# A change to a kernel

A Trainium2 kernel in raw Bass for eight cores. Each change is traced through the code before it is run; then its result is given, and at the end why.

## The inputs

From the reference program:

~~~python
D_MODEL = 1024
BATCH = 4
SEQ = 4096
DEPTH = 1
N_MEM = 256
CONV_WIDTH = D_MODEL
CONV_K = 3
POOL_WINDOWS = (2, 4, 8, 16)
POOL_GROUPS = len(POOL_WINDOWS)
POOL_WIDTH = D_MODEL
POOL_GROUP_DIM = POOL_WIDTH // POOL_GROUPS
X_HEADS = 4
X_HEAD_DIM = D_MODEL // X_HEADS
X_WIDTH = X_HEADS * X_HEAD_DIM
N_BRANCH = 3
D_FF = ((8 * D_MODEL // 3 + 255) // 256) * 256
EPS = 1e-6
IN_SPLITS = (CONV_WIDTH, CONV_WIDTH, CONV_WIDTH, POOL_WIDTH, X_WIDTH, D_MODEL, D_MODEL, D_MODEL)
D_IN = sum(IN_SPLITS)
kernel_name = "hybrid_gated_conv_pool_memxattn_block"
def setup_inputs(seed: int = 0) -> dict:
    key = jax.random.key(seed)
    ks = jax.random.split(key, 20)
    f32 = jnp.float32
    L = DEPTH
    def nrm(k, shape, fan_in):
        return jax.random.normal(k, shape, f32) * (fan_in ** -0.5)
    def gain(k, shape):
        return 1.0 + 0.05 * jax.random.normal(k, shape, f32)
    return {
        "x": jax.random.normal(ks[0], (BATCH, SEQ, D_MODEL), f32),
        "mem": jax.random.normal(ks[1], (BATCH, N_MEM, D_MODEL), f32),
        "norm_mix": gain(ks[2], (L, D_MODEL)),
        "w_in": nrm(ks[3], (L, D_MODEL, D_IN), D_MODEL),
        "conv_w": nrm(ks[4], (L, CONV_K, CONV_WIDTH), CONV_K),
        "w_conv_out": nrm(ks[5], (L, CONV_WIDTH, D_MODEL), CONV_WIDTH),
        "w_pool": nrm(ks[6], (L, POOL_GROUPS, POOL_GROUP_DIM, POOL_GROUP_DIM), POOL_GROUP_DIM),
        "pool_scale": gain(ks[7], (L, POOL_WIDTH)),
        "norm_mem": gain(ks[8], (L, D_MODEL)),
        "w_kv": nrm(ks[9], (L, D_MODEL, 2 * X_WIDTH), D_MODEL),
        "w_xattn_out": nrm(ks[10], (L, X_WIDTH, D_MODEL), X_WIDTH),
        "w_out": nrm(ks[11], (L, D_MODEL, D_MODEL), D_MODEL),
        "norm_ffn": gain(ks[12], (L, D_MODEL)),
        "w_gate": nrm(ks[13], (L, D_MODEL, D_FF), D_MODEL),
        "w_up": nrm(ks[14], (L, D_MODEL, D_FF), D_MODEL),
        "w_down": nrm(ks[15], (L, D_FF, D_MODEL), D_FF),
        "norm_final": gain(ks[16], (D_MODEL,)),
    }
~~~

## The kernel

This version passes the check below. Parts that the changes do not touch are left out, as marked.

~~~python
import numpy as np
import concourse.bass as bass
import concourse.mybir as mybir
from concourse.bass_utils import run_bass_kernel_spmd
F32 = mybir.dt.float32
BF16 = mybir.dt.bfloat16
AF = mybir.ActivationFunctionType
ALU = mybir.AluOpType
AX = mybir.AxisListType
P = 128
D = 1024
KC = 8
# ... lines 13 to 18 left out
NT = TM // P
# ... lines 20 to 32 left out
XS = ("S1", "S2", "S3")
# ... lines 34 to 49 left out
    def at(self, *step):
        sem, value = self.known["over"][step] if self.known else ("counting", 1)
        return self.handle(sem), value
class Engine:
    def __init__(self, engine):
        self.engine, self.passed = engine, {}
    def wait_ge(self, sem, value):
        if self.passed.get(sem.name, 0) < value:
            self.passed[sem.name] = value
            self.engine.wait_ge(sem, value)
# ... lines 60 to 76 left out
    place, before, holder = {}, {}, {}
# ... lines 78 to 141 left out
def emit(nc, known):
    steps = Steps(nc, known)
    done, dma, at = steps.done, steps.dma, steps.at
# ... lines 145 to 169 left out
    ring = sb("ring", (P, RING, SW), BF16)
# ... lines 171 to 208 left out
    def part(product, n):
# ... lines 210 to 226 left out
    def st(norm, which, n=1, rows=P):
# ... lines 228 to 252 left out
    h_sums = {"S1": atoms(40, 2), "S2": atoms(42, 2), "S3": wx[1], "S4": wx[0]}
    pair_sets = {"C": ((1, C_A), (1, U_A)), "X": ((1, G_X), None), "A": ((1, G_A), (1, G_P))}
    def pair_slots(q, g):
        return tuple(("PC", 1, g) if p is None else ("in",) + p + (g,) for p in pair_sets[q])
    def pair_sum(q, j, n):
        k = ("T1", "T2", "T3", "T4").index(n)
        if q == "C":
# ... lines 260 to 263 left out
    def pair_kept(q):
        return T[4][:, 0:TM] if q == "C" else xb(3)
    def pair_odd_tile(q, j):
        if q == "C":
# ... lines 268 to 282 left out
    def tensor(engine):
# ... lines 284 to 309 left out
        def first_c(j, k):
            off, n = FIRST[k]
            o = PS[:, (3 * j + k) * 512:(3 * j + k) * 512 + n]
            room(("C", 0, j, k), 1, 3 * j + k)
            pe.wait_ge(*at("loaded", ("in", 0, C_A, 0)))
            for i in ((0, 1, 2, 3), (4, 5, 6), (7, 8))[k]:
                pe.wait_ge(*at("h", 0, i))
            matmuls([(o, lw(("in", 0, C_A, 0), kc, j * P), h_view(0, kc, off - HALO, n), kc == 0, kc == KC - 1)
                     for kc in range(KC)]).then_inc(
                *done("conv_ps", ("C", 0, j, k), *([("used", ("in", 0, C_A, 0))] if (j, k) == (1, 2) else [])))
# ... lines 320 to 325 left out
        def project(kind, hf, j, slot, sem, history=False):
            pe.wait_ge(*at("loaded", slot))
# ... lines 328 to 334 left out
        def kv(v):
            for hlf in range(2):
# ... lines 337 to 339 left out
                for g in range(2):
                    pe.wait_ge(*at("loaded", ("kv", 4 * v + 2 * hlf + g)))
# ... lines 342 to 345 left out
        def a_fold():
            for n in range(8):
# ... lines 348 to 350 left out
                pe.wait_ge(*at("loaded", ("qT", h)))
# ... lines 352 to 355 left out
        def fold(g, which, hlf):
            slot = ("pT", g) if which == 0 else ("xo", g)
            b = room(("fold", g, which, hlf), 2)
            pe.wait_ge(*at("loaded", slot))
# ... lines 360 to 368 left out
                    if which == 0:
                        l, r = rg(slot, c2 * D + kc * P, c2 * D + (kc + 1) * P), wpool[:, g, c2, :]
                    else:
                        h, mc = kc // 2, kc % 2
                        l = vT[:, 2 * h + c2, mc * P:(mc + 1) * P]
                        r = rg(slot, (2 * h + c2) * 256, (2 * h + c2 + 1) * 256)
                    mms.append((o, l, r, c2 == 0, c2 == 1))
            matmuls(mms).then_inc(*done("fold_ps", ("fold", g, which, hlf), *([("used", slot)] if hlf else [])))
        def score(hf, i):
            b = room(("score", hf, i), 2)
            if hf == 0:
                pe.wait_ge(*at("A", 6))
                pe.wait_ge(*at("A", 7))
            else:
                pe.wait_ge(*at("A back"))
                pe.wait_ge(*at("h", 1, i))
            matmuls([(bank(b + hp), h_view(hf, kc, i * P, P), V_A[hf][:, kc, hp * 512:(hp + 1) * 512],
                      kc == 0, kc == KC - 1) for kc in range(KC) for hp in range(2)]).then_inc(
                *done("score_ps", ("score", hf, i)))
        def merge_chunk(hf, j):
            g = j // 2
            project("Ga", hf, j, ("in", hf, G_A, g), "merge_ps")
            pe.wait_ge(*at("loaded", ("co", hf, g)))
            pe.wait_ge(*at("z", hf, 7))
            over_tokens(("co", hf, j), ("co", hf, g), j % 2, lambda kc, a, n: zT[:, kc, a:a + n], False).then_inc(
                *done("merge_ps", ("co", hf, j), *([("used", ("co", hf, g))] if j % 2 else [])))
            project("PC", hf, j, ("PC", hf, g), "merge_ps", hf == 0)
            project("Gp", hf, j, ("in", hf, G_P, g), "merge_ps")
            project("Gx", hf, j, ("in", hf, G_X, g), "merge_ps")
            pe.wait_ge(*at("loaded", ("VO", hf, g)))
            for i in range(NT):
                pe.wait_ge(*at("pt", hf, i))
            over_tokens(("VO", hf, j), ("VO", hf, g), j % 2, lambda kc, a, n: V_PT[hf][:, kc, a:a + n], False).then_inc(
                *done("merge_ps", ("VO", hf, j), *([("used", ("VO", hf, g))] if j % 2 else [])))
        def pair_product(q, name, j, bk, w, x, first, *used):
            ins = None
            for k in range(4):
                ins = engine.matmul(bank(bk), w(k), x(k), start=first and k == 0, stop=k == 3, skip_group_check=True)
            ins.then_inc(*done("pair_ps", (q + name, j), *used))
        def pair_plain(slot, kh, j):
            return lambda k: lw(slot, kh * 4 + k, j % 2 * P)
        def pair_summed(q, j, n):
            return lambda k: pair_sum(q, j, n)[:, k * P:(k + 1) * P]
        def h_plain(tk, kh):
# ... lines 413 to 442 stand in the diff
            pair_begin("X", j)
            pair_middle("X", j)
            pair_begin("A", j)
            pair_end("X", j)
            pair_middle("A", j)
            pe.wait_ge(*at("loaded", ("co", 1, g)))
            pe.wait_ge(*at("z", 1, 7))
            over_tokens(("co", 1, j), ("co", 1, g), j % 2, lambda kc, a, n: zT[:, kc, a:a + n], False).then_inc(
                *done("merge_ps", ("co", 1, j), *([("used", ("co", 1, g))] if j % 2 else [])))
            pair_end("A", j)
            pe.wait_ge(*at("loaded", ("VO", 1, g)))
            for i in range(NT):
                pe.wait_ge(*at("pt", 1, i))
            over_tokens(("VO", 1, j), ("VO", 1, g), j % 2, lambda kc, a, n: V_PT[1][:, kc, a:a + n], False).then_inc(
                *done("merge_ps", ("VO", 1, j), *([("used", ("VO", 1, g))] if j % 2 else [])))
        def o_tile(hf, i):
            b = room(("o", hf, i), 2, 6 if hf else None)
            for q in range(4):
                pe.wait_ge(*at("loaded", ("wo", hf, q)))
            pe.wait_ge(*at("merged", hf, 7))
            matmuls([(bank(b + nb), V_M[hf][:, kc, i * P:(i + 1) * P],
                      rg(("wo", hf, nb * 2 + kc // 4), (kc % 4) * 512, (kc % 4 + 1) * 512), kc == 0, kc == KC - 1)
                     for nb in range(2) for kc in range(KC)]).then_inc(
                *done("o_ps", ("o", hf, i), *([("used", ("wo", hf, q)) for q in range(4)] if i == NT - 1 else [])))
        def product(name, hf, c, bk, w, x, first, *used):
            ins = None
            for k in range(4):
                ins = engine.matmul(bank(bk), w(k), x(k), start=first and k == 0, stop=k == 3, skip_group_check=True)
            ins.then_inc(*done("gu_ps", (name, hf, c), *used))
        def x_plain(tk, kh):
            return lambda k: HA[:, kh * 4 + k, TOK0 + tk * 512:TOK0 + (tk + 1) * 512]
        def last_product(hf, c):
            pe.wait_ge(*at("up 2", hf, c))
            product("P4", hf, c, banks.base[("guC", hf, c)], lambda k: wx[c % 2][:, 1024 + k * P:1024 + (k + 1) * P],
                    x_plain(1, 1), False)
        def gate_up(hf, c, between):
            s, e_, b = ("gu", hf, c), wx[c % 2], 3 * (c % 2)
            bA, bC, bY = b, b + 1, b + 2
            def ws(o):
                return lambda k: rg(s, o + k * P, o + (k + 1) * P)
            def we(o):
                return lambda k: e_[:, o + k * P:o + (k + 1) * P]
            def sums(n):
                return lambda k: ring[:, PLACE[("xs", n)], k * 512:(k + 1) * 512]
            room(("guA", hf, c), 1, bA)
            pe.wait_ge(*at("w sums", hf, c))
            pe.wait_ge(*at("x sums", hf, 3))
            product("P1", hf, c, bA, ws(0), x_plain(0, 0), True)
            room(("guY", hf, c), 1, bY)
            product("P5", hf, c, bY, we(0), sums("S1"), True)
# ... lines 493 to 497 left out
            product("P6", hf, c, bC, ws(1024), sums("S2"), False)
# ... lines 499 to 502 left out
            product("P7", hf, c, bC, we(512), sums("S3"), False)
# ... lines 504 to 562 left out
        def conv(hf, j, a=None, b=None, c=None):
            g = j // 2
            project("C", hf, j, ("in", hf, C_A, g), "conv_ps", hf == 0)
# ... lines 566 to 592 left out
        for j in range(8):
            pair_begin("C", j)
            pair_middle("C", j)
# ... lines 596 to 599 left out
            if j != 3:
                pair_end("C", j)
# ... lines 602 to 604 left out
            if j == 3:
                pair_end("C", j)
# ... lines 607 to 612 left out
        for hf in range(2):
# ... lines 614 to 620 left out
    def scalar(engine):
# ... lines 622 to 649 left out
        for j in range(2):
            act.wait_ge(*at("gain", 1) if j == 0 else at("a root", 8))
            for k, (off, n) in enumerate(FIRST):
                act.wait_ge(*at("C", 0, j, k))
                fn(ca_of(j)[:, off:off + n], part(("C", 0, j, k), n), AF.Copy).then_inc(
                    *done("conv_act", ("C kept", 0, j) if k == 2 else ("C part", j, k), ("emptied", ("C", 0, j, k))))
# ... lines 656 to 662 left out
        def keep_c(hf, j):
            act.wait_ge(*at("C", hf, j))
# ... lines 665 to 668 left out
            fn(like(ca_of(j)[:, lo_of(hf):TH], hf), projected(("C", hf, j), hf), AF.Copy).then_inc(
                *done("conv_act", ("C kept", hf, j), ("emptied", ("C", hf, j))))
        def tap0(hf, j):
            act.wait_ge(*at("CU", hf, j))
            act.wait_ge(*at("small"))
            if j >= 1:
                act.wait_ge(*at("z", hf, j - 1))
            engine.mul(out=T[2][:, 0:TM], in_=T[1][:, HALO - 2:HALO - 2 + TM], mul=cw(j, 0)).then_inc(
                *done("conv_act", ("tap 0", hf, j)))
# ... lines 678 to 685 left out
        for j in range(2):
            tap0(0, j)
# ... lines 688 to 698 left out
        def softmax(hf, i):
            ex, c = T[5 + i % 2], (i % 4) * 12
            act.wait_ge(*at("maximum", hf, i))
            if i >= 2:
                act.wait_ge(*at("probabilities", hf, i - 2))
            elif hf == 1:
                act.wait_ge(*(at("CU", 1, 3) if i else at("CP4", 3)))
            else:
                act.wait_ge(*at("a normed", 0))
            for h in range(4):
                ins = fn(ex[:, h * 256:(h + 1) * 256], quarter(("score", hf, i), h), AF.Exp, bias=sm[:, c + h:c + h + 1],
                         scale=1.0, accum_out=sm[:, c + 4 + h:c + 5 + h])
            ins.then_inc(*done("exp_act", ("exp", hf, i), ("emptied", ("score", hf, i))))
# ... lines 712 to 721 left out
        for j in range(2, 8):
            keep_c(0, j)
            if j >= 4:
                if j >= 6:
                    fold0(0, j - 6)
                softmax(0, 2 * (j - 4))
            tap0(0, j)
            keep_b(j)
            if j >= 4:
                softmax(0, 2 * (j - 4) + 1)
# ... lines 732 to 770 left out
                *done("gate_act", ("up", hf, j), ("emptied", ("PC", hf, j))))
            if hf == 0:
                act.wait_ge(*at("up", hf, j))
                fn(ust[:, j, :], T[4][:, TH - 16:TH], AF.Copy).then_inc(*done("gate_act", ("up stash", j)))
            if j >= 1:
                act.wait_ge(*at("P gated", hf, j - 1))
            else:
                act.wait_ge(*at("z", hf, 7))
            gate("Gp", hf, j, 1)
            if j >= 1:
                act.wait_ge(*at("merged", hf, j - 1))
            gate("Gx", hf, j, 2)
            if hf == 0 and j in (0, 2, 4):
                fold0(j // 2 + 1, 0)
                fold0(j // 2 + 1, 1)
        for j in range(8):
            merge_chunk(0, j)
        def norm2(user, name, src):
            act.wait_ge(*at(*hb_last(user)))
            fn(hbt(user)[:, :], src, AF.Square, accum_out=st(name, 0)).then_inc(*done("norm_act", ("squared",) + name))
            act.wait_ge(*at("squared", *name))
            root(name).then_inc(*done("norm_act", ("root",) + name))
        def o_norm(i):
            act.wait_ge(*at("x1", 0, i))
            norm2(("c", 0, i), ("o", i), xb(i))
        def pair_keep(q, j):
            b = banks.base[(q + " even", j)]
            act.wait_ge(*at(q + "P1", j))
            for old in sorted(banks.old[(q + " seeded", j)], key=str):
                act.wait_ge(*at("emptied", old))
            fn(bank(b + 1), bank(b), AF.Copy).then_inc(*done("pair_act", (q + "P1 copied", j)))
            act.wait_ge(*at(q + "P5", j))
            if q == "C":
                act.wait_ge(*(at("C odd 2", j - 1) if j else at("pooled", 0, 7)))
            elif q == "A":
                act.wait_ge(*at("X odd 2", j))
            elif j >= 1:
                act.wait_ge(*at("A odd 2", j - 1))
            else:
                act.wait_ge(*at("x1 stored", 0, NT - 1))
                act.wait_ge(*at("normed", "o", NT - 1))
            fn(pair_kept(q)[:, L], bank(b + 2), AF.Copy).then_inc(*done("pair_act", (q + "P5 kept", j)))
        def pair_keep_2(q, j):
            act.wait_ge(*at(q + "P6", j))
# ... lines 815 to 822 stand in the diff
            else:
                act.wait_ge(*at("merged", 0, 7))
# ... lines 825 to 830 stand in the diff
            tap0(1, j)
# ... lines 832 to 841 stand in the diff
                *done("gate_act", ("G" + q.lower() + " gate", 1, j), ("emptied", (q + " even", j)),
                      ("emptied", (q + " seeded", j))))
# ... lines 844 to 849 stand in the diff
                act.wait_ge(*at("merged", 0, 7))
            act.wait_ge(*at("up stash", j))
            fn(T[4][:, HALO - 16:HALO], ust[:, j, :], AF.Copy).then_inc(*done("gate_act", ("history", j)))
            pair_keep("A", j)
            if j >= 1:
                act.wait_ge(*at("merged", 1, j - 1))
            else:
                act.wait_ge(*at("z", 1, 7))
            pair_gate("X", j, 2)
            pair_keep_2("A", j)
            act.wait_ge(*at("A odd 1", j))
            act.wait_ge(*at("A odd 2", j))
            fn(T[1][:, 0:TM], T[1][:, 0:TM], AF.Sigmoid).then_inc(*done("gate_act", ("Gp gate", 1, j)))
            if j >= 1:
                act.wait_ge(*at("A merged", 1, j - 1))
            else:
                act.wait_ge(*at("CU", 1, 6))
            pair_gate("A", j, 0)
        for j in range(8):
            merge_pairs(j)
        def silu(hf, c):
            out = T[roles(hf, c)[2]]
            act.wait_ge(*at("P2", hf, c))
            act.wait_ge(*at("P4", hf, c))
            if c >= 2:
                act.wait_ge(*at("act", hf, c - 2))
            elif hf == 0:
                act.wait_ge(*at("merged", 1, 7))
            else:
                act.wait_ge(*at("y squared", 0, NT - 1) if c == 0 else at("out", 0, 6))
            fn(out[:, 0:TM], of(("guA", hf, c)), AF.Silu).then_inc(
                *done("ffn_act", ("silu", hf, c), ("emptied", ("guA", hf, c)), ("emptied", ("guC", hf, c))))
        def last_norm_squares(hf, i, src):
            act.wait_ge(*at("y", hf, i))
            fn(T[i % 2][:, 0:D], src, AF.Square, accum_out=st(("y", hf, i), 0)).then_inc(
                *done("norm_act", ("y squared", hf, i)))
            act.wait_ge(*at("y squared", hf, i))
            root(("y", hf, i)).then_inc(*done("norm_act", ("y root", hf, i)))
        def y_tile(hf, i):
            return T[TMP_OF[("y", hf, i)]][:, 0:D]
        def gate_up(hf, c):
            kept = T[roles(hf, c)[0]]
            act.wait_ge(*at("P1", hf, c))
            for old in sorted(banks.old[("guC", hf, c)], key=str):
# ... lines 894 to 917 left out
        def last_tile():
            q, i = TMP_OF[("y", 1, NT - 1)], NT - 1
            c = STAT[("y", 1, i)]
            for k, (c0, n) in enumerate(LASTB):
                act.wait_ge(*at("y part", k))
                fn(T[1][:, c0:c0 + n], T[q][:, c0:c0 + n], AF.Square, accum_out=stat[:, c + k:c + k + 1]).then_inc(
                    *done("norm_act", ("y part squared", k)))
            act.wait_ge(*at("y mean 2"))
            act.wait_ge(*at("y part squared", 2))
# ... lines 927 to 947 left out
    def vector(engine):
# ... lines 949 to 973 left out
            engine.tensor_copy(out=gBs[0][:, nb * 512:(nb + 1) * 512], in_=bank(banks.base[("gain", nb)])).then_inc(
                *done("take_dve", ("first gain", nb), ("emptied", ("gain", nb))))
        engine.memset(T[4][:, 0:512], 0.5).then_inc(*done("take_dve", ("warm data",)))
        dve.wait_ge(*at("first gain", 1))
        a_norm(0)
        a_norm(1)
        a_take(0)
        a_norm(2)
        a_take(1)
        a_norm(3)
        a_take(3)
        a_norm(4)
        a_norm(5)
        a_norm(6)
        a_take(4)
        a_take(5)
        a_norm(7)
        a_norm(8)
        for mt in range(2):
            dve.wait_ge(*at("mem root", mt))
            engine.reciprocal(out=st(("mem", mt), 2), in_=st(("mem", mt), 1)).then_inc(*done("norm_dve", ("mem rstd", mt)))
            dve.wait_ge(*at("mem rstd", mt))
            dve.wait_ge(*at("second gain"))
            scaled(hbt(("tpm", mt))[:, :], xb(2 + mt), ("mem", mt), 1).then_inc(*done("norm_dve", ("mem normed", mt)))
        def c_times_u(hf, j):
            lo = lo_of(hf)
            if j >= 1:
                dve.wait_ge(*at("z", hf, j - 1))
            elif hf == 0:
                dve.wait_ge(*at("gain", 1))
            else:
                dve.wait_ge(*at("merged", 0, 7))
            if hf == 1:
                engine.tensor_copy(out=T[1][:, HALO - 2:HALO], in_=pst[:, j, :]).then_inc(*done("conv_dve", ("CU before", j)))
            dve.wait_ge(*at("C kept", hf, j))
            if hf == 0:
                dve.wait_ge(*at("U", 0, j))
                tt(like(T[1][:, lo:TH], 0), thirds(("U", 0, j)), like(ca_of(j)[:, lo:TH], 0), ALU.mult).then_inc(
                    *done("conv_dve", ("CU", 0, j), ("emptied", ("U", 0, j))))
            else:
                dve.wait_ge(*at("C odd 1", j))
                dve.wait_ge(*at("C odd 2", j))
                tt(T[1][:, HALO:TH], pair_odd_tile("C", j), ca_of(j)[:, HALO:TH], ALU.mult).then_inc(
                    *done("conv_dve", ("CU", 1, j)))
# ... lines 1018 to 1023 stand in the diff
                                            in1=T[2][:, 0:TM], op0=ALU.mult, op1=ALU.add).then_inc(
                    *done("conv_dve", ("tap", k, hf, j)))
                dve.wait_ge(*at("tap", k, hf, j))
        def times_b(hf, j):
            if hf == 0:
                dve.wait_ge(*at("B kept", j))
                tt(zT[:, j, :], T[4][:, 0:TM], T[2][:, 0:TM], ALU.mult).then_inc(*done("conv_dve", ("z", 0, j)))
            else:
                dve.wait_ge(*at("B", 1, j))
                if j == 0:
                    dve.wait_ge(*at("co", 0, 7))
                tt(zT[:, j, :], of(("B", 1, j)), T[2][:, 0:TM], ALU.mult).then_inc(
# ... lines 1036 to 1041 stand in the diff
                engine.tensor_copy(out=memT[:, :, P:2 * P],
                                   in_=bank(banks.base[("tpm", 1)]).bitcast(BF16).rearrange("p (k t) -> p k t", k=8)).then_inc(
                    *done("take_dve", ("memT", 1), ("emptied", ("tpm", 1))))
        def maximum(hf, i):
            c = (i % 4) * 12
            dve.wait_ge(*at("score", hf, i))
            if i >= 4:
                dve.wait_ge(*at("exp", hf, i - 4))
            engine.tensor_reduce(out=sm[:, c:c + 4], in_=of(("score", hf, i)).rearrange("p (h m) -> p h m", h=4),
                                 axis=AX.X, op=ALU.max, negate=True).then_inc(*done("soft_dve", ("maximum", hf, i)))
        def probabilities(hf, i):
            c, ex, user = (i % 4) * 12, T[5 + i % 2], ("pt", hf, i)
            dve.wait_ge(*at("exp", hf, i))
            engine.reciprocal(out=sm[:, c + 8:c + 12], in_=sm[:, c + 4:c + 8]).then_inc(*done("soft_dve", ("1/sum", hf, i)))
            dve.wait_ge(*at("1/sum", hf, i))
            dve.wait_ge(*at(*hb_last(user)))
            tt(hbt(user).rearrange("p (h m) -> p h m", h=4), ex[:, 0:D].rearrange("p (h m) -> p h m", h=4),
               sm[:, c + 8:c + 12].unsqueeze(2).broadcast_to((P, 4, 256)), ALU.mult).then_inc(
                *done("soft_dve", ("probabilities", hf, i)))
        def fold1(g, which):
            slot = (("PC", "VO")[which], 0, g)
            dve.wait_ge(*at("fold", g, which, 1))
            if BEFORE[slot]:
                dve.wait_ge(*at("used", BEFORE[slot]))
                if BEFORE[slot][0] in ("PC", "VO"):
                    dve.wait_ge(*at("stored", BEFORE[slot]))
            dve.wait_ge(*at("folded 0", g, which))
            engine.tensor_copy(out=rg(slot, 1024, 2048), in_=of(("fold", g, which, 1))).then_inc(
                *done("take_dve", ("loaded", slot), ("emptied", ("fold", g, which, 1))))
        for j in range(2, 8):
            if j >= 4:
                k = 2 * (j - 4)
                if j >= 6:
                    fold1(0, j - 6)
                if k:
# ... lines 1077 to 1082 stand in the diff
                maximum(0, k + 1)
            if j == 2:
                for n in range(1, 8, 2):
                    dve.wait_ge(*at("afold", n))
                    engine.tensor_scalar(out=mT[:, 4:8, (n // 2) * 256:(n // 2 + 1) * 256],
                                         in0=of(("afold", n)).rearrange("p (k m) -> p k m", k=4),
                                         scalar1=1.0 / 16.0, scalar2=None, op0=ALU.mult).then_inc(
                        *done("take_dve", ("A", n), ("emptied", ("afold", n))))
        def h_sum(part):
            c = slice(part * 256, part * 256 + 256)
            x11, x12, x21, x22 = [h_block(tk, kh)[:, :, c] for tk in range(2) for kh in range(2)]
            out = {m: h_sums[m].rearrange("p (k t) -> p k t", k=4)[:, :, c] for m in h_sums}
            for i in (2 * part, 2 * part + 1, 2 * part + 4, 2 * part + 5):
                dve.wait_ge(*at("h", 1, i))
            for which in range(2):
                dve.wait_ge(*at("fold", 3, which, 1))
            tt(out["S1"], x21, x22, ALU.add).then_inc(*done("sum_dve", ("h S1", part)))
            tt(out["S3"], x11, x21, ALU.subtract).then_inc(*done("sum_dve", ("h S3", part)))
            dve.wait_ge(*at("h S1", part))
            tt(out["S2"], out["S1"], x11, ALU.subtract).then_inc(*done("sum_dve", ("h S2", part)))
            dve.wait_ge(*at("h S2", part))
            tt(out["S4"], x12, out["S2"], ALU.subtract).then_inc(*done("sum_dve", ("h sums", part)))
        def pair_sums(q, j):
            even, odd = pair_slots(q, j // 2)
            b11, b21, b12, b22 = [pair_block(s, kh, j) for s in (even, odd) for kh in range(2)]
            out = {n: pair_sum(q, j, n).rearrange("p (k n) -> p k n", k=4) for n in ("T1", "T2", "T3", "T4")}
            dve.wait_ge(*at("loaded", even))
            dve.wait_ge(*at("loaded", odd))
            if q == "C" and j == 0:
                dve.wait_ge(*at("A+P", 0, 7))
            elif q == "C" and j == 4:
                dve.wait_ge(*at("x1 stored", 0, NT - 1))
                dve.wait_ge(*at("normed", "o", NT - 1))
            elif j >= 1:
                dve.wait_ge(*at(q + "P4", j - 1))
            else:
                i = NT - 4 if q == "X" else NT - 3
                dve.wait_ge(*at("x1 stored", 0, i))
                dve.wait_ge(*at("normed", "o", i))
            tt(out["T1"], b12, b11, ALU.subtract).then_inc(*done("sum_dve", ("T1", q, j)))
            tt(out["T3"], b22, b12, ALU.subtract).then_inc(*done("sum_dve", ("T3", q, j)))
            dve.wait_ge(*at("T1", q, j))
            tt(out["T2"], b22, out["T1"], ALU.subtract).then_inc(*done("sum_dve", ("T2", q, j)))
            dve.wait_ge(*at("T2", q, j))
            tt(out["T4"], b21, out["T2"], ALU.subtract).then_inc(*done("sum_dve", ("pair sums", q, j)))
        def pair_odd(q, j, k):
            out, kept = pair_odd_tile(q, j), pair_kept(q)
            if k == 1:
                dve.wait_ge(*at(q + "P3", j))
                dve.wait_ge(*at(q + "P1+P6 kept", j))
                if q == "C":
# ... lines 1134 to 1141 left out
                tt(out[:, L], bank(banks.base[(q + " odd", j)]), kept[:, R], ALU.add).then_inc(
                    *done("pair_dve", (q + " odd 1", j), ("emptied", (q + " odd", j))))
            else:
                dve.wait_ge(*at(q + "P7", j))
                dve.wait_ge(*at(q + "P5 kept", j))
                tt(out[:, R], bank(banks.base[(q + " seeded", j)]), kept[:, L], ALU.add).then_inc(
                    *done("pair_dve", (q + " odd 2", j)))
# ... lines 1149 to 1153 left out
        def a_merged(hf, j):
# ... lines 1155 to 1158 left out
            else:
                dve.wait_ge(*at("z", hf, 7))
                dve.wait_ge(*at("probabilities", hf, 7))
# ... lines 1162 to 1183 left out
        def merge_chunk(hf, j):
# ... lines 1185 to 1199 left out
            if j == 7:
                pair_sums("C", 0)
# ... lines 1202 to 1206 left out
        def pooled(hf, j):
            grp, w, up = j // 2, 2 << (j // 2), T[4]
            sums, last, free = pool_tiles(w)
            for src, dst, k in sums:
# ... lines 1211 to 1213 left out
                dve.wait_ge(*at("window", hf, j, 2 * k))
            po = T[free]
            ins = engine.scalar_tensor_tensor(out=po[:, 0:TM], in0=T[last][:, HALO:TH], scalar=1.0 / w, in1=up[:, HALO:TH],
                                              op0=ALU.mult, op1=ALU.subtract)
            if hf == 0:
                ins.then_inc(*done("merge_dve", ("pool rest", j)))
                dve.wait_ge(*at("small"))
                tt(tmp16[:, :], T[last][:, HALO:HALO + 16], invc(grp), ALU.mult).then_inc(
                    *done("merge_dve", ("pool start", j)))
                dve.wait_ge(*at("pool start", j))
                ins = tt(po[:, 0:16], tmp16[:, :], up[:, HALO:HALO + 16], ALU.subtract)
            ins.then_inc(*done("merge_dve", ("pooled", hf, j)))
            return po
        def x_sums(hf, p):
            x11, x12, x21, x22 = x_quarter(0, 0, p), x_quarter(0, 1, p), x_quarter(1, 0, p), x_quarter(1, 1, p)
            dve.wait_ge(*at("c", hf, p))
            dve.wait_ge(*at("c", hf, p + 4))
            if hf == 0 and p == 0:
                for n in XS:
                    dve.wait_ge(*at("used", BEFORE[("xs", n)]))
            tt(x_sum("S1", p), x21, x22, ALU.add)
            tt(x_sum("S3", p), x11, x21, ALU.subtract).then_inc(*done("sum_dve", ("x sums taken", hf, p)))
            dve.wait_ge(*at("x sums taken", hf, p))
            tt(x_sum("S2", p), x_sum("S1", p), x11, ALU.subtract).then_inc(*done("sum_dve", ("x S2", hf, p)))
            dve.wait_ge(*at("x S2", hf, p))
            tt(x21, x12, x_sum("S2", p), ALU.subtract).then_inc(*done("sum_dve", ("x sums", hf, p)))
        probabilities(0, 7)
        for j in range(8):
            merge_chunk(0, j)
        def o_add(hf, i):
            dve.wait_ge(*at("o", hf, i))
            dve.wait_ge(*at("o x", hf, i))
            tt(xb(i), of(("o", hf, i)), xb(i), ALU.add).then_inc(*done("res_dve", ("x1", hf, i), ("emptied", ("o", hf, i))))
        def norm2(user, name, src):
            dve.wait_ge(*at("root", *name))
            engine.reciprocal(out=st(name, 2), in_=st(name, 1)).then_inc(*done("norm_dve", ("rstd",) + name))
            dve.wait_ge(*at("rstd", *name))
            dve.wait_ge(*at("third gain"))
            scaled(hbt(user)[:, :], src, name, 0).then_inc(*done("norm_dve", ("normed",) + name))
        def o_step(i):
            if 1 <= i <= NT:
                norm2(("c", 0, i - 1), ("o", i - 1), xb(i - 1))
            if i < NT:
                o_add(0, i)
# ... lines 1258 to 1287 stand in the diff
            dve.wait_ge(*at("loaded", s))
            if c >= 2:
                dve.wait_ge(*at("P7", hf, c - 2))
            tt(wx[c % 2][:, 0:1024].rearrange("p (a b) -> p a b", a=2), quads[:, 2:4, :], quads[:, 0:4:2, :],
               ALU.subtract).then_inc(*done("sum_dve", ("w T1 T3", hf, c)))
            dve.wait_ge(*at("w T1 T3", hf, c))
            tt(rg(s, 1024, 1536), rg(s, 1536, 2048), wx[c % 2][:, 0:512], ALU.subtract).then_inc(
                *done("sum_dve", ("w T2", hf, c)))
        def w_sum_b(hf, c):
            s = ("gu", hf, c)
            dve.wait_ge(*at("w T2", hf, c))
            if c >= 2:
                dve.wait_ge(*at("P4", hf, c - 2))
            tt(wx[c % 2][:, 1024:1536], rg(s, 512, 1024), rg(s, 1024, 1536), ALU.subtract).then_inc(
                *done("sum_dve", ("w sums", hf, c)))
        def merge_pairs(j):
            if j >= 1:
# ... lines 1305 to 1310 stand in the diff
            po = pooled(1, j)
            if 2 <= j <= 5:
                x_sums(0, j - 2)
            pair_odd("A", j, 1)
            pair_odd("A", j, 2)
            if j < 7:
                pair_sums("X", j + 1)
            p_gated(1, j, po)
            if j < 7:
                pair_sums("A", j + 1)
            else:
                dve.wait_ge(*at("AP3", 7))
                w_sum_a(0, 0)
# ... lines 1324 to 1330 stand in the diff
        def y_tile(hf, i):
            return T[TMP_OF[("y", hf, i)]][:, 0:D]
        def last_norm(hf, i):
            dve.wait_ge(*at("y root", hf, i))
            engine.reciprocal(out=st(("y", hf, i), 2), in_=st(("y", hf, i), 1)).then_inc(*done("norm_dve", ("y rstd", hf, i)))
            dve.wait_ge(*at("y rstd", hf, i))
            dve.wait_ge(*at("fourth gain"))
            scaled(y_tile(hf, i), y_tile(hf, i), ("y", hf, i), 1).then_inc(*done("norm_dve", ("y normed", hf, i)))
        def activated(hf, c):
            up, si = roles(hf, c)[1:]
            dve.wait_ge(*at("silu", hf, c))
            dve.wait_ge(*at("up 1", hf, c))
            dve.wait_ge(*at("up 2", hf, c))
            if hf == 1 and c == 0:
                dve.wait_ge(*at("down", 0, NT - 1))
            tt(actT[:, c, :], T[si][:, 0:TM], T[up][:, 0:TM], ALU.mult).then_inc(*done("ffn_dve", ("act", hf, c)))
        def up_1(hf, c):
            kept, up = roles(hf, c)[:2]
            dve.wait_ge(*at("P3", hf, c))
            dve.wait_ge(*at("P1+P6 kept", hf, c))
            if hf == 1 and c < 2:
                dve.wait_ge(*at("out", 0, (5, 4)[c]))
            tt(T[up][:, L], bank(banks.base[("guY", hf, c)]), T[kept][:, R], ALU.add).then_inc(
                *done("ffn_dve", ("up 1", hf, c), ("emptied", ("guY", hf, c))))
        def up_2(hf, c):
            kept, up = roles(hf, c)[:2]
            dve.wait_ge(*at("P7", hf, c))
            dve.wait_ge(*at("P5 kept", hf, c))
            tt(T[up][:, R], bank(banks.base[("guC", hf, c)]), T[kept][:, L], ALU.add).then_inc(
                *done("ffn_dve", ("up 2", hf, c)))
        def gate_up(hf, c):
            if c >= 1:
                up_2(hf, c - 1)
            if c + 1 < NF:
                w_sum_a(hf, c + 1)
            if hf == 0 and 3 <= c <= 6:
                o_add(1, 2 * c - 6)
            if c + 1 < NF:
                w_sum_b(hf, c + 1)
            if c >= 1:
                activated(hf, c - 1)
            elif hf == 1:
                last_norm(0, NT - 1)
            if hf == 0 and 3 <= c <= 6:
                o_add(1, 2 * c - 5)
# ... lines 1376 to 1394 left out
        def last_tile():
# ... lines 1396 to 1398 left out
            for k, (c0, n) in enumerate(LASTB):
                y = T[q][:, c0:c0 + n]
                dve.wait_ge(*at("down", 1, i, k))
                tt(y, part(("down", 1, i, k), n), y, ALU.add).then_inc(*done("res_dve", ("y part", k)))
                dve.wait_ge(*at("y part", k))
                tt(T[0][:, c0:c0 + n], y, gBs[1][:, c0:c0 + n], ALU.mult).then_inc(*done("norm_dve", ("y gained", k)))
                if k == 1:
                    dve.wait_ge(*at("y part squared", 1))
# ... lines 1407 to 1417 left out
        for hf in range(2):
# ... lines 1419 to 1424 left out
    def gpsimd(engine):
        pool = Engine(engine)
        def load(slot, src):
# ... lines 1428 to 1432 left out
            engine.dma_start(out=rg(slot, 0, SW), in_=src).then_inc(*dma("slot%d" % PLACE[slot], ("loaded", slot)))
# ... lines 1434 to 1438 left out
        engine.dma_start(out=ident[:, :], in_=ident_d.ap()).then_inc(*dma("ident_loaded", ("ident",)))
# ... lines 1440 to 1452 left out
        engine.dma_start(out=atoms(42, 2), in_=w_pool_d.ap()).then_inc(*dma("wpool_loaded", ("wpool",)))
# ... lines 1454 to 1493 left out
    def sync(engine):
# ... lines 1495 to 1499 left out
        engine.dma_start(out=grow, in_=gains_d[0, 0:1, :]).then_inc(*dma("grow_loaded", ("grow",)))
        engine.dma_start(out=T[6][0:HALO, 0:D], in_=x_d[0:HALO, :]).then_inc(*dma("x0_loaded", ("x", 0)))
        for i in range(NT):
            engine.dma_start(out=xs(i), in_=x_rows(i)).then_inc(*dma("x%d_loaded" % (i + 1), ("x", i + 1)))
        engine.dma_start(out=small[:, :], in_=small_d.ap()).then_inc(*dma("small_loaded", ("small",)))
        engine.dma_start(out=gBs[1][:, :], in_=gains_d[1]).then_inc(*dma("gain1_loaded", ("second gain",)))
# ... lines 1506 to 1510 left out
        engine.dma_start(out=a_scr.ap(), in_=atoms(16, 8)).then_inc(*dma("a_stored", ("A stored",)))
        def turn_probabilities(hf, i):
            sp.wait_ge(*at("probabilities", hf, i))
# ... lines 1514 to 1518 left out
        def store_fold(g, which):
            slot, scr = (("PC", "VO")[which], 0, g), (pc_scr, vo_scr)[which]
            sp.wait_ge(*at("loaded", slot))
# ... lines 1522 to 1529 left out
        def load_o(hf, i):
            if hf == 0 and i < 4:
                sp.wait_ge(*at("b normed", i + 4))
            elif hf == 0 or i < 4:
                sp.wait_ge(*at("x1 stored", 0, i - 4 if hf == 0 else i + 4))
                sp.wait_ge(*at("normed", "o", i - 4 if hf == 0 else i + 4))
                if hf == 1 and i != 2:
                    sp.wait_ge(*{0: at("XP4", 7), 1: at("AP4", 7), 3: at("A odd 2", 7)}[i])
# ... lines 1538 to 1576 left out
        engine.dma_start(out=atoms(8, 8), in_=a_scr.ap()).then_inc(*dma("a_loaded", ("A back",)))
# ... lines 1578 to 1644 left out
        for hf in range(2):
# ... lines 1646 to 1666 left out
    B, S, _ = x.shape
# ... lines 1668 to 1716 left out
    in_maps, (B, S) = _host_inputs(inputs)
# ... lines 1718 to 1726 left out
~~~

## The check

Each version is built for the chip and then run in the instruction-level simulator with its race detector on. The run must end, and the outputs must be finite and agree with the reference within bounds. A version can fail by a data race, a semaphore race, a deadlock, NaN or inf, wrong values, a read of memory that it has not written, or a refusal by the build. The simulator fills memory that was never written with NaN and refuses most reads of bytes that still belong to an earlier tile.

## Change 1, to the kernel above

~~~diff
--- before.py
+++ after.py
@@ -413,30 +413,41 @@
             return lambda k: HB[:, kh * 4 + k, tk * 512:(tk + 1) * 512]
         def h_summed(n):
             return lambda k: h_sums[n][:, k * 512:(k + 1) * 512]
+        def h_ready(name):
+            for part in range(2):
+                pe.wait_ge(*at(name, part))
         def pair_begin(q, j):
             even = pair_slots(q, j // 2)[0]
             b = banks.turn(3)
             room((q + " even", j), 1, b)
             pe.wait_ge(*at("loaded", even))
-            pe.wait_ge(*at("pair sums", q, j))
-            for p in range(2):
-                pe.wait_ge(*at("h sums", p))
+            for i in range(NT):
+                pe.wait_ge(*at("h", 1, i))
             pair_product(q, "P1", j, b, pair_plain(even, 0, j), h_plain(0, 0), True)
             room((q + " odd", j), 1, b + 2)
+            pe.wait_ge(*at("T1", q, j))
+            h_ready("h S1")
             pair_product(q, "P5", j, b + 2, pair_summed(q, j, "T1"), h_summed("S1"), True)
         def pair_middle(q, j):
             even, odd = pair_slots(q, j // 2)
             b = banks.base[(q + " even", j)]
             banks.put((q + " seeded", j), b + 1, 1)
             pe.wait_ge(*at(q + "P1 copied", j))
+            pe.wait_ge(*at("T2", q, j))
+            h_ready("h S2")
             pair_product(q, "P6", j, b + 1, pair_summed(q, j, "T2"), h_summed("S2"), False)
             pair_product(q, "P2", j, b, pair_plain(even, 1, j), h_plain(0, 1), False, *([("used", even)] if j % 2 else []))
             pe.wait_ge(*at(q + "P5 kept", j))
+            pe.wait_ge(*at("loaded", odd))
+            h_ready("h sums")
             pair_product(q, "P3", j, b + 2, pair_plain(odd, 1, j), h_summed("S4"), False, *([("used", odd)] if j % 2 else []))
             pe.wait_ge(*at(q + "P1+P6 kept", j))
+            pe.wait_ge(*at("T3", q, j))
+            h_ready("h S3")
             pair_product(q, "P7", j, b + 1, pair_summed(q, j, "T3"), h_summed("S3"), False)
         def pair_end(q, j):
             pe.wait_ge(*at(q + " odd 2", j))
+            pe.wait_ge(*at("pair sums", q, j))
             pair_product(q, "P4", j, banks.base[(q + " seeded", j)], pair_summed(q, j, "T4"), h_plain(1, 1), False)
         def merge_pairs(j):
             g = j // 2
@@ -815,8 +826,6 @@
             fn(pair_kept(q)[:, R], bank(banks.base[(q + " seeded", j)]), AF.Copy).then_inc(
                 *done("pair_act", (q + "P1+P6 kept", j)))
         def keep_pair_c(j):
-            pair_keep("C", j)
-            pair_keep_2("C", j)
             act.wait_ge(*at("CP4", j))
             if j >= 2:
                 act.wait_ge(*at("CU", 1, j - 2))
@@ -825,6 +834,8 @@
             fn(ca_of(j)[:, HALO:TH], of(("C even", j)), AF.Copy).then_inc(
                 *done("conv_act", ("C kept", 1, j), ("emptied", ("C even", j)), ("emptied", ("C seeded", j))))
         for j in range(4):
+            pair_keep("C", j)
+            pair_keep_2("C", j)
             keep_pair_c(j)
             if 3 * j < NT:
                 o_norm(3 * j)
@@ -832,10 +843,13 @@
             for i in range(3 * j + 1, min(3 * j + 3, NT)):
                 o_norm(i)
         for j in range(4, 8):
+            pair_keep("C", j)
+            pair_keep_2("C", j)
+            if j > 4:
+                softmax(1, 2 * (j - 4) - 1)
             keep_pair_c(j)
+            tap0(1, j)
             softmax(1, 2 * (j - 4))
-            tap0(1, j)
-            softmax(1, 2 * (j - 4) + 1)
         def pair_gate(q, j, tile):
             act.wait_ge(*at(q + "P4", j))
             fn(T[tile][:, 0:TM], of((q + " even", j)), AF.Sigmoid).then_inc(
@@ -844,6 +858,8 @@
         def merge_pairs(j):
             pair_keep("X", j)
             pair_keep_2("X", j)
+            if j == 0:
+                softmax(1, NT - 1)
             if j >= 1:
                 act.wait_ge(*at("pooled", 1, j - 1))
             else:
@@ -1018,6 +1034,7 @@
             dve.wait_ge(*at("CU", hf, j))
             if hf == 0:
                 engine.tensor_copy(out=pst[:, j, :], in_=T[1][:, TH - 2:TH]).then_inc(*done("conv_dve", ("CU stash", j)))
+        def taps(hf, j):
             dve.wait_ge(*at("tap 0", hf, j))
             for k in (1, 2):
                 engine.scalar_tensor_tensor(out=T[2][:, 0:TM], in0=T[1][:, HALO - 2 + k:HALO - 2 + k + TM], scalar=cw(j, k),
@@ -1036,6 +1053,7 @@
                     *done("conv_dve", ("z", 1, j), ("emptied", ("B", 1, j))))
         for j in range(2):
             c_times_u(0, j)
+            taps(0, j)
             times_b(0, j)
             if j == 0:
                 dve.wait_ge(*at("tpm", 1))
@@ -1077,6 +1095,7 @@
                     probabilities(0, k - 1)
                 maximum(0, k)
             c_times_u(0, j)
+            taps(0, j)
             times_b(0, j)
             if j >= 4:
                 probabilities(0, k)
@@ -1258,30 +1277,34 @@
         for j in range(4):
             pair_odd("C", j, 1)
             pair_odd("C", j, 2)
-            if 3 * j <= NT + 1:
-                o_step(3 * j)
+            o_step(3 * j)
+            pair_sums("C", j + 1)
             c_times_u(1, j)
-            pair_sums("C", j + 1)
             if j < 3:
                 o_step(3 * j + 1)
+            taps(1, j)
             times_b(1, j)
             if j < 3:
                 o_step(3 * j + 2)
         for j in range(4, 8):
             k = 2 * (j - 4)
             if k:
-                probabilities(1, k - 1)
+                probabilities(1, k - 2)
+                maximum(1, k - 1)
             pair_odd("C", j, 1)
             pair_odd("C", j, 2)
+            if k:
+                probabilities(1, k - 1)
             maximum(1, k)
-            c_times_u(1, j)
             if j < 7:
                 pair_sums("C", j + 1)
+            c_times_u(1, j)
+            taps(1, j)
             times_b(1, j)
-            probabilities(1, k)
-            maximum(1, k + 1)
             if j >= 6:
                 pair_sums(("X", "A")[j - 6], 0)
+        probabilities(1, NT - 2)
+        maximum(1, NT - 1)
         def w_sum_a(hf, c):
             s = ("gu", hf, c)
             quads = rg(s, 0, SW).rearrange("p (a b) -> p a b", a=4)
@@ -1305,6 +1328,8 @@
                 x_merged(1, j - 1)
             pair_odd("X", j, 1)
             pair_odd("X", j, 2)
+            if j == 0:
+                probabilities(1, NT - 1)
             dve.wait_ge(*at("X odd 1", j))
             dve.wait_ge(*at("X odd 2", j))
             dve.wait_ge(*at("history", j))
@@ -1324,7 +1349,6 @@
                 w_sum_b(0, 0)
             a_merged(1, j)
             p_added(1, j, po)
-        probabilities(1, 7)
         for j in range(8):
             merge_pairs(j)
         x_merged(1, 7)
~~~

### Trace

1. The hunks, in order.
 - PE `h_ready`, `pair_begin`, `pair_middle`, `pair_end`: the one wait on `pair sums` and `h sums` before P1 is split into waits on T1, T2, T3, `pair sums`, the h steps and `loaded` odd.
 - ACT `keep_pair_c`: the two keep calls move to the callers. For j = 4..7, `softmax(1, 2(j-4)-1)` goes between the keeps and `keep_pair_c`, and `tap0` goes ahead of `softmax(1, 2(j-4))`.
 - ACT `merge_pairs(0)`: gains `softmax(1, NT - 1)`.
 - DVE `c_times_u`: split, with the tail becoming `taps`; both half-0 loops call it.
 - DVE C loops: `pair_sums("C", j + 1)` moves ahead of `c_times_u(1, j)`; probabilities and maxima move later.
 - DVE `merge_pairs(0)`: receives `probabilities(1, NT - 1)`; the old `probabilities(1, 7)` is removed.
 - No new buffer, shape, PSUM operand or semaphore appears, so no space sum is needed.

2. Does every product still have its operands?
 - P1 reads the even slot and HB. `loaded` even and `at("h", 1, i)` for all i cover both.
 - P5 reads T1 and S1. `at("T1", q, j)` and `h_ready("h S1")` over both parts cover them.
 - P6 reads T2 and S2 and waits for both. P2 reads the even slot and HB, already covered.
 - P3 reads the odd slot and S4. `loaded` odd is new, and `h sums` follows the write of S4.
 - P7 reads T3 and S3, with waits for each. P4 reads T4 behind `pair sums`.
 - Every awaited name is produced once per (q, j) or part, by DVE on `sum_dve`. Closed.

3. Are T1..T4 overwritten early? `pair_sums(q, j)` waits `at(q + "P4", j - 1)`. P4 is the last product of its pair on PE, and MATMULs complete in program order. C at j = 4 instead waits for x1 stores and norms, as before; the C storage choice is left out, and that condition is unchanged. Closed.

4. Can a slot be reloaded while DVE still reads it? P2 carries `("used", even)` at odd j and P3 carries `("used", odd)`. T4 reads b21, which is in the even slot.
 - Odd slot: its readers on DVE are T1, T3 and T2, issued in that order on `sum_dve`. P6 waited for T2 before P3. Closed.
 - Even slot: P2 waits only for T2, so T4 needs another path.

5. Even slot, q = C, j = 1. DVE iteration 0 runs `pair_sums("C", 1)` and then `c_times_u(1, 0)`. ACT runs `tap0(1, 0)`, which waits `CU(1, 0)`, before `pair_keep("C", 1)`. The Trainium skill describes VectorE and ScalarE queues as strict FIFO, and a semaphore attached to an engine instruction as firing at that instruction's completion. The printed path is T4, CU, tap 0, `P1 copied`, P6, P2. For j = 5 and 7, tap0 of j - 1 also precedes the keeps of j. The move of `pair_sums` ahead of `c_times_u` supplies this path.

6. Even slot, q = A. `pair_sums("A", j)` precedes `pair_odd("X", j, 2)` on DVE. PE runs `pair_begin("A", j)`, then `pair_end("X", j)`, which waits `X odd 2`, then `pair_middle("A", j)`. A's T4 therefore precedes AP2. Closed, j = 0 included.

7. Even slot, q = X, j = 1. T4 is issued on DVE in merge 0, after `A odd 2` of 0. `pair_keep("X", 1)` waits `A odd 2` of 0, which lies before it. `pair_end("X", 1)` waits for `pair sums`, but follows P2.
 - The printed waits give no direct edge from X's T4 to P2 here. T4 starts as soon as T2 is done, while P6 and P2 still have eight 512-column matmuls to run and a reload must then follow.
 - An edge can come from bank reuse: `a_merged(1, 0)` follows X's T4 and is on the path that consumes co. It can also come from gpsimd having waited first for `used` G_A, since AP2 follows `pair_end("X", 1)`.
 - Bank rotation, PLACE and the load order are left out. This stays a possible data race, not a proven one.

8. Do softmax tiles and statistics survive? The tile is `T[5 + i % 2]`.
 - `softmax(1, i)` waits `probabilities(1, i - 2)` for i >= 2. At j = 5, k = 2: DVE issues probabilities 0, maximum 1, pair_odd, probabilities 1, maximum 2. ACT issues keeps, softmax 1, keep C, tap 0, softmax 2. Softmax 2 needs probabilities 0, already issued.
 - At j = 7, k = 6: DVE takes probabilities 4, maximum 5, odds, probabilities 5, maximum 6. After the loop come probabilities 6 and maximum 7. Each index occurs once from 0 to 7.
 - `sm` columns use i % 4. Maximum 7 waits exp 3, and probabilities 3 was issued earlier on DVE. Closed.

9. Can the new order deadlock in the C loop?
 - At j = 5, softmax 1 needs maximum 1, which DVE issues before `pair_odd("C", 5, 1)`.
 - Probabilities 1 needs softmax 1, which ACT issues before it waits for CP4. The pair odd steps need the keeps, which are earlier still.
 - `pair_sums` waits CP4 of the same j, and `c_times_u` already needed CP4 through `C kept`.
 - For j < 3, `o_step(3j + 1)` now precedes taps; its root comes from `o_norm(3j)`, which ACT runs before tap0. Closed.
 - A pair bank that overlaps score(1, 2(j-4)+1) would make ACT wait on its own later softmax. Bank assignment is left out, so nothing printed establishes that overlap.

10. The last softmax. ACT runs X keeps, softmax 7, then the history copy. DVE runs maximum 7 before merge 0, X odds, probabilities 7, then pooled. Probabilities 7 needs nothing later than softmax 7. PE reads `V_PT` only after `pt` 1, 7, behind `pair_end("A", 0)`. The chain has no cycle.

11. Half 0 and taps. Both callers add `taps(0, j)` directly after `c_times_u(0, j)`, so that instruction order is the old one. For half 1, `taps` still waits `tap 0`, and tap 0 waits CU and the previous z. T[1] and T[2] keep their owners. Closed.

12. Forecast: operand readiness, tile reuse and the engine cycle close on printed lines. The riskiest access is T4's read of the even slot after P2 may release it. C is closed by tap 0's wait on CU, and A by `pair_end("X", j)`'s wait on `X odd 2`. X depends on load order or bank reuse in lines left out, and an unsafe reload there would be a data race, the leading failure. A bank deadlock ranks below it. A narrow pass is expected.

Verdict before the run: it passes the check (chance of passing: 57 in 100).

### Result

The version failed with a data race.

~~~text
RaceCondition: Single-core race (core 0)
WRITE(ring) without proper synchronization with prior op READ(ring) which is DVE instruction #365, but this WRITE is only synchronized with DVE instructions through #364. The current op is SDMA packets on SWDGE queue 0 (qPoolDynamic) engines 0,1,2,3,4,5,6,7,8,9,10,11,12,13,14,15 (#75 on engine 0).
Prior Instruction I-8192 : DVE TensorTensor out=[dt.bfloat16@arena_set+34304:[[45056, 128], [1, 512]]] in=[dt.bfloat16@ring_set+1152:[[24576, 128], [256, 4], [1, 128]], dt.bfloat16@arena_set+33280:[[45056, 128], [1, 512]]] op=AluOpType.subtract  update:S[sum_dve]++1
Current Instruction I-9602 :  PL DMACopy out=[dt.bfloat16@ring_set:[[24576, 128], [1, 2048]]] in=[dt.float32@w_in_set+6553600:[[2048, 128], [1, 2048]]] queue=qPoolDynamic mode=Copy oob_is_err=True cce_op=AluOpType.bypass single_packet=False ant_dge_precooked=False  update:S[slot0]+=16
~~~

## Trying a fix

Step 7 found this. DVE #365 is an odd-j T4: ring offset 1152 is b21 in `slot0`; arena 33280 and 34304 are T2 and T4, likely X's. The reload sees only #364, T2. P2's release must follow `pair sums`; waiting in `pair_middle` covers every pair.

~~~diff
--- before.py
+++ after.py
@@ -437,4 +437,5 @@
             h_ready("h S2")
             pair_product(q, "P6", j, b + 1, pair_summed(q, j, "T2"), h_summed("S2"), False)
+            pe.wait_ge(*at("pair sums", q, j))
             pair_product(q, "P2", j, b, pair_plain(even, 1, j), h_plain(0, 1), False, *([("used", even)] if j % 2 else []))
             pe.wait_ge(*at(q + "P5 kept", j))
~~~

P2 now starts after T4 has read the even slot, so a reload that waits for `used` is ordered behind #365. P6 already waits for T2, and T4 needs nothing further after T2, so the added wait makes no cycle. P1, P5 and P6 still start early. The remaining risk is a second race or a bank conflict in left-out lines from the moved softmax steps; a pass is more likely. Chance of passing: 82 in 100.

The patched version passed the check.

The run confirms that holding P2 for `pair sums` removes the reported race; it was not run on a chip. The storage lines that would name the pair are left out, but steps 5 and 6 order T4 before P2 for C and A on printed lines, which leaves X. The patch cures the fault. It gives up P2's overlap with T4, and at even `j`, where P2 releases nothing, the order is not needed. Moving `("used", even)` onto P4 would be another place, not run. The wait in `pair_end` is now redundant.

## Why change 1 failed

An instruction that releases a slot must follow every read of that slot that no other path orders before the reload, reads by other engines included. P2 at odd `j` signals `("used", even)`, while in the X pair T4 on DVE may still have b21 to read there. Before the change, `pair_begin` waited `pair sums` ahead of P1, so PE had all four sums behind it before any release.

The ordering gap is real, since the Trainium skill says engines are ordered only through semaphores. T4 normally has P6 and P2 as head start, so visible harm on a chip is unclear and not run.

The trace in hindsight. Step 7 reached the fault and did not act on it. It found that `pair_end("X", 1)` waits for `pair sums` "but follows P2" and that the printed waits link T4 to P2 by no direct edge. It then let conjectured edges, bank reuse through `a_merged(1, 0)` and the pool's load order, keep the verdict at a pass. The head start of eight matmuls is timing, which orders nothing. Step 12 named this race as the leading failure and still forecast a pass.

Step 9 is also too broad: "`pair_sums` waits CP4 of the same j" fails for `pair_sums("C", 4)`, which waits `x1 stored` and `normed` at NT - 1. The additions and norms behind those two waits are issued by the end of iteration j = 2; the store's own lines are left out, but the patched version keeps this order and passes, so no deadlock follows.

Step 1 gives a wrong range: the softmax between the keeps and `keep_pair_c` stands under `if j > 4`, so it runs for j = 5..7 and not for j = 4. Nothing later in the trace rests on that. Step 2 says that DVE produces every awaited name on `sum_dve`; the new wait for `loaded` odd is outside that, since a load signals on its slot's own semaphore. That wait is still sound.

To carry over. When one wait for a group of sums is split per consumer, check that the instruction releasing a source slot still follows every sum that reads the slot, including sums it does not itself consume; a head start in time is no order.
